# A change to a kernel

A Trainium2 kernel in Tile. Each change is traced through the code before it is run; then its result is given, and at the end why.

## The inputs

From the reference program:

~~~python
D_MODEL = 1024
BATCH = 1
SEQ = 512
DEPTH = 2
N_A_LAYERS = max(1, DEPTH // 2)
N_B_LAYERS = DEPTH - N_A_LAYERS
DIFF_HEADS = 8
DIFF_QK_DIM = 64
DIFF_V_DIM = 2 * DIFF_QK_DIM
T5_BUCKETS = 32
T5_MAX_DISTANCE = 128
MLA_HEADS = 16
MLA_QK_NOPE = 128
MLA_QK_ROPE = 64
MLA_V_DIM = 128
MLA_Q_LORA = 512
MLA_KV_LORA = 256
ROPE_BASE = 10000.0
D_FF = 2816
CONV_WIDTH = 3
PLE_DIM = 256
Q_BLOCK = 128
RMS_EPS = 1e-6
NEG_INF = -1e30
POS_OFFSET_MAX = 1024
DEPTH_2 = 1
HEAD_DIM = 64
NSA_HEADS = 8
NSA_KV_HEADS = 2
NSA_GROUP = NSA_HEADS // NSA_KV_HEADS
CMP_BLOCK = 32
CMP_STRIDE = 16
CMP_HIDDEN = 256
SLC_BLOCK = 64
N_SELECT = 16
WINDOW = 512
NSA_Q_BLOCK = 64
N_BRANCH = 3
CONV_CHANNELS = 256
CONV_WIDTH_2 = 31
GLA_HEADS = 4
GLA_KEY_DIM = 128
GLA_VALUE_DIM = 256
GLA_GATE_RANK = 16
GLA_TAU = 16.0
GLA_CHUNK = 64
REL_BUCKETS = 32
REL_MAX_DIST = 128
D_FF_2 = -(-8 * D_MODEL // (3 * 256)) * 256
EPS = 1e-6
NEG = -1e30
BIG = 1e30
D_IN = sum(IN_SPLITS)
def setup_inputs(seed=0):
    out = dict(first_inputs(seed))
    for name, value in second_inputs(seed + 1).items():
        if name != "x":
            out[name + "_2"] = value
    return out
def setup_inputs(seed=0):
    import zlib
    import numpy as np
    out = dict(_drawn_inputs(seed))
    spreads = {}
    factors = {'a_lam_k1': 8.0,
     'a_lam_q2': 8.0,
     'kv_norm': 4.376,
     'ckv_norm': 4.806,
     'k_nope_norm': 8.0,
     'k_pe_norm': 8.0,
     'b_cq_norm': 8.0,
     'b_q_nope_norm': 8.0,
     'b_q_pe_norm': 8.0,
     'ffn_conv_b': 3.396,
     'ple_norm': 5.78,
     'mix_norm_g_2': 2.68,
     'cmp_pos_k_2': 8.0,
     'cmp_w1_k_2': 3.303,
     'cmp_b1_k_2': 64.0,
     'cmp_w2_k_2': 3.269,
     'cmp_pos_v_2': 15.627,
     'cmp_b1_v_2': 64.0,
     'conv_b_2': 23.45,
     'conv_ln_g_2': 22.548,
     'conv_ln_b_2': 64.0,
     'gla_b_alpha_2': 8.0,
     'gla_norm_g_2': 7.083,
     'ple_norm_g_2': 200.0,
     'ffn_norm_g_2': 8.0,
     'p_2': 3.754,
     'ple_w_gate_2': 5.343,
     'ple_w_proj_2': 3.758}
    for name, (base, spread) in spreads.items():
        noise = np.random.default_rng([zlib.crc32(name.encode()), seed]).standard_normal(out[name].shape)
        drawn = base * np.exp(spread * noise) if base else spread * noise
        out[name] = jnp.asarray(drawn.astype(out[name].dtype))
    for name, factor in factors.items():
        out[name] = (out[name] * factor).astype(out[name].dtype)
    return out
~~~

## The kernel

This version passes the check below. Parts that the changes do not touch are left out, as marked.

~~~python
import math
from contextlib import ExitStack
import numpy as np
import concourse.bass as bass
import concourse.tile as tile
from concourse import mybir
from concourse.masks import make_identity
from concourse._compat import with_exitstack
F32 = mybir.dt.float32
F32R = mybir.dt.float32r
I32 = mybir.dt.int32
AF = mybir.ActivationFunctionType
ALU = mybir.AluOpType
AX = mybir.AxisListType
P = 128
S = 512
NT = S // P
RB = 2
WB = 4
HB = 12
A_ORDER = "p0 v0 p1 p2 p3 v1"
SBS = 4
WTS = 3
OBS = 6
BT_T = 2000.0
LANES_A = 4
CONV_GAP = 1000.0
LAT = 200.0
FAC = 1.0
MIX_ORDER = "conv b gla k q0 kv a q1 q2 q3"
SL = 1.0
D = 1024
EPS = 1e-6
LAM_INIT = 0.8 - 0.6 * math.exp(0.0)
NEG = -1e30
def t5_thresholds():
    return [b if b < 16 else math.ceil(16.0 * 8.0 ** ((b - 16) / 16.0) - 1e-9) for b in range(32)]
def const_onehot():
    thr = t5_thresholds()
    oh = np.zeros((33, 640), np.float32)
    for x in range(640):
        d = 511 - x
        if d < 0:
            oh[32, x] = 1.0
        else:
            oh[max(b for b in range(32) if thr[b] <= d), x] = 1.0
    return oh
def const_invf():
    f = np.float32
    return np.exp(f(-math.log(10000.0)) * np.arange(32, dtype=f) * f(2.0 / 64)).astype(f)
def consts():
    return {"c_onehot": const_onehot(), "c_invf": const_invf()}
class Flag:
    def __init__(self):
        self.done = False
class Order:
    def __init__(self):
        self.now, self.end, self.n, self.threads = 0.0, 0.0, 0, []
        self.bank = {}
        self.bank_at = {}
        self.ready = {}
    def add(self, gen, rank=1):
        self.n += 1
        self.threads.append([rank, self.n, gen, None])
        self.threads.sort(key=lambda j: (j[0], j[1]))
    def run(self, until=None):
        while self.threads and not (until is not None and until.done):
            nxt, wake = None, math.inf
            for j in self.threads:
                w = j[3]
                if w is None or (callable(w) and w()) or (isinstance(w, Flag) and w.done) or (
                        isinstance(w, float) and w <= self.now):
                    nxt = j
                    break
                if isinstance(w, float):
                    wake = min(wake, w)
            if nxt is None:
                assert wake < math.inf, "threads wait for each other"
                self.now = wake
                continue
            self.end = self.now
            try:
                nxt[3] = next(nxt[2])
            except StopIteration:
                self.threads.remove(nxt)
class Engine:
    def __init__(self, od, raw, fixed, word):
        self.od, self.raw, self.fixed, self.word, self.busy = od, raw, fixed, word, []
    def slot(self, start, cost):
        self.busy = [b for b in self.busy if b[1] > self.od.now]
        for i, (a, b) in enumerate(self.busy):
            if start + cost <= a:
                break
            start = max(start, b)
        self.busy.append((start, start + cost))
        self.busy.sort()
        return start + cost
    def __getattr__(self, name):
        fn, od = getattr(self.raw, name), self.od
        if "dma" in name:
            return fn
        def issue(*args, **kw):
            out = [kw["out"] if "out" in kw else args[0]] + ([kw["accum_out"]] if "accum_out" in kw else [])
            aps = [a for a in (*args, *kw.values()) if isinstance(a, bass.AP)]
            n = max(math.prod(a.shape[1:]) for a in aps)
            start = max([od.now] + [od.ready.get(a.tensor.name, 0.0) for a in aps[0 if "out" in kw else 1:]])
            end = self.slot(start, (self.fixed + self.word * n) * FAC) + LAT
            od.end = max(od.end, end)
            for a in out:
                od.ready[a.tensor.name] = end
            for a in aps:
                if a.tensor.name in od.bank:
                    od.bank[a.tensor.name] = end
            return fn(*args, **kw)
        return issue
class Issue:
    def __init__(self, od, nc):
        self.tensor, self.sync = nc.tensor, nc.sync
        self.vector = Engine(od, nc.vector, 70.0, 1.05)
        self.scalar = Engine(od, nc.scalar, 190.0, 0.75)
        self.gpsimd = Engine(od, nc.gpsimd, 350.0, 1.0)
class Slots:
    def __init__(self, n):
        self.n, self.used = n, 0
    def take(self, k=1):
        if self.used + k > self.n:
            yield lambda: self.used + k <= self.n
        self.used += k
    def give(self, k=1):
        self.used -= k
class Normed:
    def __init__(self):
        self.flag = [Flag() for _ in range(NT)]
class Model:
    def __init__(self, ctx, tc, I, O):
# ... lines 136 to 140 left out
        pool = lambda name, **k: ctx.enter_context(tc.tile_pool(name=name, **k))
# ... lines 142 to 148 left out
        self.ident = self.cp.tile([P, P], F32, name="ident", tag="ident")
        make_identity(tc.nc, self.ident)
        self.mhalf = self.cp.tile([P, 32], F32, name="mhalf", tag="mhalf")
        nc.gpsimd.memset(self.mhalf, -0.5)
        self.h = self.hp.tile([P, NT, D], F32, name="h", tag="h")
        self.X = [self.hp.tile([P, 8, S], F32R, name=f"X{i}", tag=f"X{i}") for i in range(2)]
    def x_at(self, k, t):
        return [y[:, k, t * P:(t + 1) * P] for y in self.X]
    def x_feat(self, k, c0, n):
        return [y[:, k, c0:c0 + n] for y in self.X]
    def phase(self, name, bufs=1, **k):
        return self.tc.tile_pool(name=name, bufs=bufs, reuse_waits="tile", **k)
    def uid(self, s):
        self.n += 1
        return f"{s}{self.n}"
    def ptile(self, tag):
        n = {"acc": 4, "tr": 2, "s": 2}[tag]
        t = self.ps.tile([P, 512], F32, name=self.uid(tag), tag=tag, bufs=n)
        ring = self.rings[tag]
        if len(ring) == n:
            ring.sort(key=lambda b: self.od.bank[b])
            self.od.bank_at[t.tensor.name] = self.od.bank.pop(ring.pop(0))
        ring.append(t.tensor.name)
        self.od.bank[t.tensor.name] = self.od.now
        return t
    def free(self, tag):
        ring = self.rings[tag]
        n = {"acc": 4, "tr": 2, "s": 2}[tag]
        return self.od.now if len(ring) < n else float(max(self.od.now, min(self.od.bank[b] for b in ring)))
    def bank(self, tag):
        while (at := self.free(tag)) > self.od.now:
            yield float(at)
    def sleep(self, ns):
        return self.od.now + SL * float(ns)
    def due(self, *aps):
        od = self.od
        return float(max([od.now] + [od.ready.get(a.tensor.name, 0.0) for a in aps]) if aps else od.end)
    @staticmethod
    def wait(*flags):
        for f in flags:
            while not f.done:
                yield f
    def after(self, fn, flag=None, rank=0):
        at = self.due()
        def gen():
            yield at
            yield from self.bank("tr")
            fn()
            if flag is not None:
                yield self.due()
                flag.done = True
        self.od.add(gen(), rank)
    def pe(self, out, cost):
        od, name = self.od, out.tensor.name
        od.now = max(od.now, od.bank_at.pop(name, 0.0)) + cost
        od.ready[name] = od.now + LAT
        if name in od.bank:
            od.bank[name] = od.now
        od.end = max(od.end, od.now)
    def mm(self, out, a, b, start, stop):
        n = math.prod(b.shape[1:])
        self.pe(out, max(0.4217 * n, 107.0) if b.dtype == F32R else max(1.687 * n, 213.0))
        self.nc.tensor.matmul(out, lhsT=a, rhs=b, start=start, stop=stop)
    def mm3(self, out, a, b, start, stop):
        self.mm(out, a[0], b[1], start, False)
        self.mm(out, a[0], b[0], False, False)
        self.mm(out, a[1], b[0], False, stop)
    def tr(self, out, src):
        self.pe(out, 109.0)
        self.nc.tensor.transpose(out, src, self.ident[:src.shape[0], :src.shape[0]])
    def transpose(self, src, n=4, tag="tr"):
        pt = self.ptile(tag).rearrange("p (n q) -> p n q", q=P)[:, :n, :]
        for j in range(n):
            self.tr(pt[:, j, :], src[:, j * P:(j + 1) * P])
        return pt
    def bcast_row(self, pool, src, n, tag, **k):
        t = pool.tile([P, n], F32, name=self.uid(tag), tag=tag, **k)
        self.nc.gpsimd.dma_start(t, src.partition_broadcast(P))
        return t
    def rstd(self, ss, n, dim, eps=EPS):
        nc = self.nc
        nc.vector.tensor_scalar(ss, ss, 1.0 / dim, eps, op0=ALU.mult, op1=ALU.add)
        nc.gpsimd.tensor_tensor(ss, ss, self.mhalf[: ss.shape[0], :n], op=ALU.pow)
        return ss
    def stat(self, shape, tag):
        return self.st.tile(shape, F32, name=self.uid(tag), tag=tag)
    def split(self, hi, lo, x):
        self.nc.scalar.activation(hi, x, AF.Copy)
        self.nc.vector.tensor_sub(lo, x, hi.bitcast(F32))
    def split_keys(self, hi, lo, rows):
        h = [slice(0, 64), slice(64, 128)]
        for e in range(2):
            for i in (e, 1 - e):
                self.nc.scalar.activation(hi[h[i], e, :], rows[e], AF.Copy)
            self.nc.vector.tensor_sub(lo[h[e], e, :], rows[e], hi[h[e], e, :].bitcast(F32))
    def split_halves(self, out, x, scale=1.0):
        h = [slice(0, 64), slice(64, 128)]
        for j in range(2):
            hi, lo = out[h[j], j, :], out[h[1 - j], j, :]
            self.nc.scalar.activation(hi, x[h[j], :], AF.Copy, scale=scale)
            self.nc.vector.scalar_tensor_tensor(lo, x[h[j], :], scale, hi.bitcast(F32), op0=ALU.mult, op1=ALU.subtract)
    def split_gain(self, hi, lo, x, g):
        self.nc.scalar.activation(hi, x, AF.Identity, scale=g)
        self.nc.vector.scalar_tensor_tensor(lo, x, g, hi.bitcast(F32), op0=ALU.mult, op1=ALU.subtract)
    def rows_T(self, out, rows):
# ... lines 254 to 256 left out
        raw = self.sc.tile([n, P], F32, name=self.uid("colr"), tag="colr", bufs=3)
# ... lines 258 to 269 left out
    def weight(self, n, parts, gain=None):
        nc = self.nc
        raw = self.wp.tile([P, 1024], F32, name=self.uid("wr"), tag="wr", bufs=RB)
        hi = self.wp.tile([P, 1024], F32R, name=self.uid("wh"), tag="wh", bufs=WB)
        lo = self.wp.tile([P, 1024], F32R, name=self.uid("wl"), tag="wl", bufs=WB)
# ... lines 275 to 286 left out
    def weight_cols(self, k0, m, pieces, gain=None):
        w = sum(p[2] for p in pieces)
        parts, at = [], 0
        for M, c0, n in pieces:
            parts.append((lambda r, at=at, n=n: r.rearrange("p (a w) -> p a w", w=w)[:, :, at:at + n],
                          M[k0 * P:(k0 + m) * P, c0:c0 + n].rearrange("(a p) n -> p a n", p=P)))
            at += n
        g = None if gain is None else [gain[:, k:k + 1] for k in range(k0, k0 + m)]
        return self.weight(m * w, parts, g)
# ... lines 296 to 300 left out
        def mms(t, u, hi, lo):
            for i in range(min(per, nk - u * per)):
                k = u * per + i
                self.mm3(ps[t][:, :n], lhs(k, t), (hi[:, i * n:(i + 1) * n], lo[:, i * n:(i + 1) * n]),
                         k == 0, k == nk - 1)
                yield
        def load(u):
            a = (u * per, min(per, nk - u * per), pieces)
            return unit(*a) if unit else self.weight_cols(*a, gain=gain)
# ... lines 310 to 333 left out
        def part(ps, u, cols, c):
            for a in range(per):
                k = u * per + a
                self.mm3(ps, [cols(y[:, a * w:(a + 1) * w]) for y in units[u]], self.x_feat(k, c * n, n), k == 0, k == 7)
                yield
# ... lines 339 to 380 left out
    def add_h(self, c0, then=None):
        def evac(t, ps):
            hs = self.h[:, t, c0:c0 + ps.shape[-1]]
            self.nc.vector.tensor_add(hs, hs, ps)
            if then is not None:
                then(t)
        return evac
    def normed(self):
        nc = self.nc
        x = Normed()
        def work(t):
            yield from self.xs.take()
            xn = self.sc.tile([P, D], F32, name=self.uid("xn"), tag="xn")
# ... lines 394 to 406 left out
    def rel_rows(self, pp, table, name):
        nc = self.nc
        tb = pp.tile([33, 8], F32, name=self.uid("tb"), tag="tb")
        nc.vector.memset(tb, NEG)
        nc.scalar.dma_start(tb[:32, :], table)
        oh = pp.tile([33, 640], F32, name=self.uid("oh"), tag="oh")
        nc.scalar.dma_start(oh, self.I["c_onehot"])
        rv = pp.tile([8, 640], F32, name=self.uid("rv"), tag="rv")
# ... lines 415 to 418 left out
        row = self.dp.tile([8, 640], F32, name=name, tag=name)
        nc.sync.dma_start(row, rv)
        return row
    def rel_fill(self, m, row):
        self.nc.sync.dma_start(m[:, :P * 640].rearrange("h (p x) -> p h x", x=640),
                               row.unsqueeze(0).broadcast_to([P, row.shape[0], 640]))
    def rel_tile(self, name, shape):
        return self.dp.tile([*shape, P * 644], F32, name=name, tag=name)
    @staticmethod
    def skew(m, c0, n):
        return m[:, 127 + c0:127 + c0 + P * 639].rearrange("h (p x) -> h p x", x=639)[:, :, :n]
    def pos_parts(self, T, raw, shape, tag=""):
        hi = T(shape, I32, tag + "p0")
        nc = self.tc.nc
        nc.vector.tensor_scalar(hi, raw, 12, None, op0=ALU.arith_shift_right)
        nc.vector.tensor_scalar(raw, raw, 4095, None, op0=ALU.bitwise_and)
        hf, lf = T(shape, F32, tag + "p1"), T(shape, F32, tag + "p2")
        nc.vector.tensor_copy(hf, hi)
        nc.vector.tensor_copy(lf, raw)
        return hf, lf
    def pos_test(self, la):
        nc = self.nc
        fi = la.tile([1, 1], I32, name="posfi", tag="posfi")
        with self.phase("pos0") as pp:
            T = lambda shape, dt, tag: pp.tile(shape, dt, name=self.uid(tag), tag=tag)
# ... lines 444 to 455 left out
    def bias_a(self, B, fi):
        nc, I, tc = self.nc, self.I, self.tc
        EV, EP, ES = mybir.EngineType.DVE, mybir.EngineType.Pool, mybir.EngineType.SP
        pos = I["positions"]
        with self.phase("pos") as pp:
            T = lambda shape, dt, tag: pp.tile(shape, dt, name=self.uid(tag), tag=tag)
# ... lines 462 to 502 left out
    def columns(self, first):
        I, cp = self.I, self.cp
        chunks = lambda v: v.rearrange("(c p) -> c p", p=P)
        if first:
            out = cp.tile([P, 16], F32, name="gcol1", tag="gcol1")
# ... lines 508 to 511 left out
        out = cp.tile([P, 66], F32, name="gcol2", tag="gcol2")
        heads = cp.tile([P, 3], F32, name="gcol4", tag="gcol4")
# ... lines 514 to 525 left out
        def second():
            yield from self.rows_T(heads, [I["a_q_norm"], I["a_k_norm"], I["a_sub_norm"]])
            for nm, f in (("a_q_norm", 0.125), ("a_sub_norm", 1.0 - LAM_INIT)):
                self.nc.vector.tensor_scalar(self.g[nm], self.g[nm], f, None, op0=ALU.mult)
        self.od.add(second(), 0)
        out1, rows1 = out, rows
        def third():
# ... lines 533 to 537 left out
            for l in range(2):
                w = cp.tile([P, 176], F32, name=f"cw{l}", tag=f"cw{l}")
# ... lines 540 to 542 left out
            out, rows, at = cp.tile([P, 104], F32, name="gcol3", tag="gcol3"), [], 0
            self.ccw, self.cpos, self.cb1 = [], [], []
            for c in range(2):
                self.ccw.append(out[:, at:at + 34])
                at += 34
                rows += [I["conv_w_2"][0][:, c * P:(c + 1) * P]] + [
                    I[k][:, c * P:(c + 1) * P] for k in ("conv_b_2", "conv_ln_g_2", "conv_ln_b_2")]
            for nm in "kv":
                self.cpos.append(out[:, at:at + 16])
                self.cb1.append(out[:, at + 16:at + 18])
# ... lines 553 to 557 left out
    def layer_a(self, nxt):
# ... lines 559 to 569 left out
        with self.phase("la") as pp:
            T1 = lambda name: pp.tile([P, 1], F32, name=name, tag=name)
            B = [self.rel_tile(f"biasB{i}", [1 + NT, 2]) for i in range(4)]
# ... lines 573 to 575 left out
            lt = pp.tile([P, 4, 64], F32, name="lt", tag="wT", bufs=WTS)
            for i, nm in enumerate(("a_lam_q1", "a_lam_k1", "a_lam_q2", "a_lam_k2")):
                nc.gpsimd.dma_start(lt[:, i, :], I[nm][0].partition_broadcast(P))
            ls = pp.tile([P, 2], F32, name="ls", tag="ls")
# ... lines 580 to 590 left out
            qk, vs, used = [], [None, None], [0] * 4
            made, done, begun, fB, pools = Flag(), Flag(), Flag(), Flag(), [pp]
            qns, obs, sbs, wts = Slots(3), Slots(OBS), Slots(SBS), Slots(WTS)
            unit = lambda k0, m, pieces: first.pop(0) if first else self.weight_cols(k0, m, pieces, ga)
            h = [slice(0, 64), slice(64, 128)]
            def pair(i):
# ... lines 597 to 602 left out
                q = pool.tile([P, 2, 2, S], F32R, name=self.uid("qs"), tag="qs")
                kh = pool.tile([P, 2, 2, S], F32R, name=self.uid("kh"), tag="kh")
                kl = pool.tile([P, 2, 2, S], F32R, name=self.uid("kl"), tag="kl")
# ... lines 606 to 608 left out
                def evac(t, ps):
                    yield from qns.take()
                    qn = pp.tile([P, 8, 64], F32, name=self.uid("qn"), tag="qn", bufs=3)
# ... lines 612 to 617 left out
                    def pe():
                        pt = self.transpose(qn.rearrange("p g d -> p (g d)"))
                        ts = slice(t * P, (t + 1) * P)
                        for c in range(2):
                            a, b = h[c], h[1 - c]
                            self.split_gain(q[a, c, :, ts], q[b, c, :, ts], pt[a, 0:2], qg[a])
                            self.split_gain(kh[a, c, :, ts], kl[a, c, :, ts], pt[a, 2:4], kg[a])
                            nc.gpsimd.tensor_copy(kh[b, c, :, ts], kh[a, c, :, ts])
                        qns.give()
# ... lines 627 to 629 left out
            def values(half):
                yield from self.wait(*([fB] if half else []))
                v = vs[half] = pools[half].tile([P, NT, 512], F32, name=self.uid("v"), tag="v")
                def evac_v(t, ps):
                    nc.scalar.activation(v[:, t, :], ps, AF.Copy)
                    fv[half][t].done = True
                yield from self.gemm_tok(self.x_at, 8, [(W, 2048 + half * 512, 512)], evac_v, lambda t: [], unit=unit)
            def produce():
                for job in A_ORDER.split():
                    yield from (pair if job[0] == "p" else values)(int(job[1]))
                made.done = True
                for c in range(2):
                    yield from self.gemm_tok(self.x_at, 4, [(Wo, c * 512, 512)], self.add_h(c * 512),
                                             lambda t: [fo[0][t]])
                yield from self.gemm_rows(lambda k, t: self.x_at(4 + k, t), 4,
                                          lambda c, k0: self.weight_cols(4 + k0, 2, [(Wo, c * 512, 512)]),
                                          lambda t: [fo[1][t]], nxt()[1])
                done.done = True
# ... lines 648 to 650 left out
            def fetch():
                for i, t in [(i, t) for i in range(4) for t in range(NT)]:
                    n = (t + 1) * P
                    if t == 0 and i < 3:
                        self.rel_fill(B[i + 1][0], row[2 * i + 2:2 * i + 4])
                    yield from self.xs.take()
                    bt = self.sc.tile([P, 2, S], F32, name=self.uid("xn"), tag="xn")
                    tile = B[i][bass.ds(which[0] * (t + 1), 1)].rearrange("o h x -> (o h) x")
                    nc.sync.dma_start(bt[:, :, :n], self.skew(tile, 384 - t * P, n).rearrange("h p n -> p h n"))
                    bias[i, t], left[i, t] = (bt, od.now + BT_T), 2
            def read(i, t):
                used[i] += 1
                left[i, t] -= 1
                if not left[i, t]:
                    self.xs.give()
            def lane():
                while steps:
                    i, t, j = steps.pop(0)
                    half = i // 2
                    yield from self.wait(fB, *fqk[i][:t + 1])
                    while (i, t) not in bias:
                        yield lambda: (i, t) in bias
                    bt, at = bias[i, t]
                    yield float(at)
                    if (half, t) not in os:
                        ob = os[half, t] = [None, 0, Flag()]
                        yield from obs.take()
                        ob[0] = pp.tile([P, 512], F32, name=self.uid("o"), tag="o", bufs=OBS)
                        ob[2].done = True
                    ob = os[half, t]
                    yield from self.wait(ob[2])
                    yield from self.attn_a(pp, bt[:, j], 2 * i + j, t, qk[i], read, vs, fv[half], ob[0], nlam, sbs, wts)
                    ob[1] += 1
                    if ob[1] == 4:
                        od.add(self.sub_norm(pp, ob[0], t, half, sg, made, fo[half][t], qns, obs), 0)
            od.add(produce(), 1)
            with self.phase("rel") as pr:
# ... lines 688 to 698 left out
    def sub_norm(self, pp, o, t, half, sg, ready, flag, qns, obs):
# ... lines 700 to 702 left out
        on = pp.tile([P, 4, P], F32, name=self.uid("on"), tag="qn", bufs=3)
# ... lines 704 to 716 left out
    def attn_a(self, pp, bt, h, qt, qk, read, vs, fv, o, nlam, sbs, wts):
# ... lines 718 to 721 left out
        sb = pp.tile([P, 2, S], F32, name=self.uid("sb"), tag="sb", bufs=SBS)
# ... lines 723 to 745 left out
        wT = pp.tile([P, NT, P], F32, name=self.uid("wT"), tag="wT", bufs=WTS)
# ... lines 747 to 754 left out
    def ffn_ple(self, x, token_of, src, combine, W_out, gain, p, w_gate, w_proj, ple_gain, nxt, name):
        nc, od = self.nc, self.od
        done = Flag()
        with self.phase(name) as pp:
            pT = [pp.tile([P, 2, S], F32R, name=self.uid("pT"), tag=f"pT{i}") for i in range(2)]
            pw = pp.tile([P, NT, D], F32, name=self.uid("pw"), tag="pw")
            fp, fw = [Flag() for _ in range(2)], [Flag() for _ in range(2)]
            def embed():
                for j in range(2):
                    raw = pp.tile([P, 2, 256], F32, name=self.uid("praw"), tag="praw", bufs=2)
                    nc.scalar.dma_start(raw, p[j * 256:(j + 1) * 256, :].rearrange("(t q) d -> q t d", q=P))
                    yield self.sleep(20000)
                    tp = self.ptile("tr").rearrange("p (k t q) -> p k t q", k=2, q=P)
                    for tt in range(2):
                        for k in range(2):
                            self.tr(tp[:, k, tt, :], raw[:, tt, k * P:(k + 1) * P])
                    d = [y[:, :, j * 256:(j + 1) * 256].rearrange("p k (t q) -> p k t q", q=P) for y in pT]
                    self.split(d[0], d[1], tp)
                od.add(project(), 2)
            def project():
                yield from self.wait(late)
                for c in range(2):
                    def evac(t, ps, c=c):
                        nc.scalar.activation(pw[:, t, c * 512:(c + 1) * 512], ps, AF.Copy)
                    yield from self.gemm_tok(lambda k, t: [y[:, k, t * P:(t + 1) * P] for y in pT], 2,
                                             [(w_proj, c * 512, 512)], evac, lambda t: [], tail=1)
                    fw[c].done = True
            late = Flag()
            def hidden(i, hid, a, g):
                y = combine(pp, i, a, g)
                hh = pp.tile([P, S], F32R, name=self.uid("hh"), tag="hh", bufs=HB)
                hl = pp.tile([P, S], F32R, name=self.uid("hl"), tag="hl", bufs=HB)
                self.split(hh, hl, y)
                hid.append((hh, hl))
            def units_of(tiles):
                w = len(tiles) * P
                cols = [(M, c0 + tiles[0] * P, w) for M, c0 in (src(0), src(1))]
                return [self.weight_cols(2 * u, 2, cols, gain) for u in range(4)]
            def part(ps, u, unit, tiles, j, c0, n):
                w = len(tiles) * P
                for a in range(2):
                    k = u * 2 + a
                    for which in range(2):
                        c = (a * 2 + which) * w + j * P
                        self.mm3(ps[which][:, c0:c0 + n], [y[:, c:c + P] for y in unit],
                                 self.x_feat(k, c0, n), k == 0, k == 7)
                        yield
            def main():
# ... lines 803 to 840 left out
                for c in range(2):
                    if c == 1:
                        nx = nxt(pp)
                    def evac(t, ps, c=c):
                        sl = slice(c * 512, (c + 1) * 512)
                        y = pp.tile([P, 512], F32, name=self.uid("sg"), tag="sg", bufs=2)
                        nc.scalar.activation(y, ps, AF.Sigmoid)
                        nc.vector.tensor_mul(y, y, pw[:, t, sl])
                        nc.vector.tensor_add(self.h[:, t, sl], self.h[:, t, sl], y)
                        if c == 1:
                            nx[1](t)
# ... lines 852 to 858 left out
    def conv_ffn(self, l):
        nc, I, cw = self.nc, self.I, self.cw[l]
        def combine(pp, i, psa, psg):
            c = []
            for which, ps in ((0, psa), (1, psg)):
                m = which * 22 + i
                y = pp.tile([P, S], F32, name=self.uid("cv"), tag=f"cv{which}", bufs=2)
# ... lines 866 to 875 left out
    def glu_ffn(self):
        nc, I = self.nc, self.I
        def combine(pp, i, psg, psu):
            y = pp.tile([P, S], F32, name=self.uid("gl"), tag="gl", bufs=2)
            nc.scalar.activation(y, psg, AF.Silu)
            nc.vector.tensor_mul(y, y, psu)
            return y
        Ws = (I["ffn_w_gate_2"][0], I["ffn_w_up_2"][0])
        return (lambda which: (Ws[which], 0)), combine, I["ffn_w_down_2"][0]
    def rope_tables(self, pool):
        nc, I = self.nc, self.I
        T = lambda name, dt=F32: pool.tile([P, NT, 32], dt, name=self.uid(name), tag=name)
        raw = pool.tile([P, NT], I32, name="rpos", tag="rpos")
        nc.gpsimd.dma_start(raw, I["positions"].rearrange("o (t p) -> p (o t)", p=P))
        pf = pool.tile([P, NT], F32, name="rposf", tag="rposf")
# ... lines 891 to 913 left out
    def rope_gain(self, pool, cos, sin, g, tag):
        nc = self.nc
        A = pool.tile([P, NT, 2, 32], F32, name=self.uid(tag), tag=tag + "A")
        Bt = pool.tile([P, NT, 2, 32], F32, name=self.uid(tag), tag=tag + "B")
        gb = lambda a: g[:, a * 32:(a + 1) * 32].unsqueeze(1).broadcast_to([P, NT, 32])
        for a in range(2):
            nc.vector.tensor_mul(A[:, :, a, :], cos, gb(a))
            nc.vector.tensor_mul(Bt[:, :, a, :], sin, gb(1 - a))
        nc.vector.tensor_scalar(Bt[:, :, 0, :], Bt[:, :, 0, :], -1.0, None, op0=ALU.mult)
        return A, Bt
    def layer_b(self, x, nxt):
# ... lines 925 to 927 left out
        with self.phase("lb") as pp:
            self.rows_c = self.rel_tile("rowsC", [8])
            kg, qg = self.g["k_nope_norm"], self.g["b_q_nope_norm"]
            mask = pp.tile([P, S], F32, name="mask", tag="mask")
# ... lines 932 to 934 left out
            ckvT = [pp.tile([P, 2, S], F32R, name=f"ckvT{i}", tag=f"ckvT{i}") for i in range(2)]
            kpeT = [pp.tile([P, S], F32R, name=f"kpeT{i}", tag=f"kpeT{i}") for i in range(2)]
            fkv, fcq = flags(NT), flags(NT)
            cns, kns, rots, wts, sbs = Slots(2), Slots(3), Slots(1), Slots(2), Slots(3)
            with self.phase("lb0") as p0:
# ... lines 940 to 948 left out
                def evac_dkv(t, ps):
                    yield from cns.take()
                    ss = self.stat([P, 2], "ss2")
                    junk = p0.tile([P, 512], F32, name=self.uid("junk"), tag="junk", bufs=2)
# ... lines 953 to 956 left out
                    cn = p0.tile([P, 256], F32, name=self.uid("cn"), tag="cn", bufs=2)
                    nc.vector.scalar_tensor_tensor(cn, ps[:, :256], ss[:, 0:1], gckv, op0=ALU.mult, op1=ALU.mult)
                    u = p0.tile([P, 2, 32], F32, name=self.uid("kx"), tag="kx", bufs=2)
                    y = p0.tile([P, 2, 2, 32], F32, name=self.uid("ky"), tag="ky", bufs=2)
                    z = p0.tile([P, 2, 32], F32, name=self.uid("kz"), tag="kz", bufs=2)
# ... lines 962 to 968 left out
                    def pe():
                        sl = slice(t * P, (t + 1) * P)
                        self.split(ckvT[0][:, :, sl], ckvT[1][:, :, sl], self.transpose(cn, 2))
                        tp = self.transpose(y.rearrange("p a b d -> p (a b d)"), 1)
                        self.split(kpeT[0][:, sl], kpeT[1][:, sl], tp[:, 0, :])
                        cns.give()
                    self.after(pe, fkv[t])
                def evac_dq(t, ps):
                    ss = self.stat([P, 1], "ss")
                    junk = p0.tile([P, 512], F32, name=self.uid("junk"), tag="junk", bufs=2)
                    nc.scalar.activation(junk, ps, AF.Square, accum_out=ss)
                    self.rstd(ss, 1, 512)
                    cq = pp.tile([P, 512], F32, name=self.uid("cq"), tag="cq", bufs=4)
                    nc.vector.scalar_tensor_tensor(cq, ps, ss, gcq, op0=ALU.mult, op1=ALU.mult)
                    def pe():
                        dst = [y[:, :4, t * P:(t + 1) * P] for y in self.X]
                        self.split(dst[0], dst[1], self.transpose(cq))
                    self.after(pe, fcq[t])
                def down():
                    yield from self.gemm_tok(self.x_at, 8, [(I["w_dkv"], 0, 320)], evac_dkv, lambda t: [x.flag[t]],
                                             tail=4, gain=self.g["kv_norm", 0])
                    yield from self.gemm_tok(self.x_at, 8, [(I["b_w_dq"][0], 0, 512)], evac_dq, lambda t: [],
                                             gain=self.g["attn_norm", 1])
                    ready.done = True
# ... lines 993 to 998 left out
            with self.phase("lb1") as p1:
                made = [flags(2 * NT + 1) for _ in range(8)]
                ended = [flags(2) for _ in range(8)]
                chunk, oxs, done = {}, {}, Flag()
                def produce():
                    for ch in range(8):
                        if ch >= 2:
                            yield from self.wait(*ended[ch - 2])
                        if ch == 0:
                            yield from self.wait(*fkv, *fcq)
                        if ch == 4:
                            self.rel_fill(self.rows_c, row)
                        chunk[ch] = [None, None]
                        yield from self.mla_kv(p1, ch, lckv, kg, chunk[ch], made[ch][:NT], kns)
                        yield from self.mla_q(p1, ch, self.x_at, qg, qA, qB, chunk[ch], made[ch][NT:], kns, rots)
                def lane():
                    while heads:
                        ch, j = heads.pop(0)
                        g = ch // 2
                        yield from self.wait(*made[ch])
                        if g >= 2:
                            yield from self.wait(wo[g - 2])
                        if g not in oxs:
                            oxs[g] = [y[:, 4:, :] for y in self.X] if g % 2 == 0 else (
                                p1.tile([P, 4, S], F32R, name=self.uid("oxh"), tag="oxh"),
                                p1.tile([P, 4, S], F32R, name=self.uid("oxl"), tag="oxl"))
                        yield from self.attn_b(p1, j, chunk[ch], kpeT, mask, [y[:, (ch % 2) * 2 + j, :] for y in oxs[g]],
                                               ended[ch][j], wts, sbs)
# ... lines 1027 to 1046 left out
    def mla_kv(self, pp, ch, lhs, kg, out, made, kns):
        nc = self.nc
        kT = pp.tile([P, 2, S], F32, name=self.uid("kT"), tag="kT", bufs=2)
        v = pp.tile([P, NT, 2, P], F32, name=self.uid("v"), tag="v", bufs=2)
        out[0] = (kT, v)
        def evac(t, ps):
# ... lines 1053 to 1055 left out
            sq = pp.tile([P, 2, P], F32, name=self.uid("sq"), tag="sq", bufs=2)
# ... lines 1057 to 1060 left out
            kn = pp.tile([P, 2, P], F32, name=self.uid("kn"), tag="kn", bufs=3)
            nc.vector.tensor_mul(kn, p4[:, :, 0, :], ss.unsqueeze(2).broadcast_to([P, 2, P]))
            def pe():
                tp = self.transpose(kn.rearrange("p h d -> p (h d)"), 2)
                nc.scalar.activation(kT[:, :, t * P:(t + 1) * P], tp, AF.Identity, scale=kg)
                kns.give()
            self.after(pe, made[t])
        yield from self.gemm_tok(lhs, 2, [(self.I["w_ukv"], ch * 512, 512)], evac, lambda t: [], tail=1)
    def mla_q(self, pp, ch, lhs, qg, qA, qB, out, made, kns, rots):
        nc = self.nc
        qT = pp.tile([P, 2, S], F32, name=self.uid("qT"), tag="qT", bufs=2)
        qpT = pp.tile([P, 2, S], F32R, name=self.uid("qpT"), tag="qpT", bufs=2)
        pe_ = pp.tile([P, NT, 2, 64], F32, name=self.uid("pe"), tag="pe", bufs=2)
        out[1] = (qT, qpT)
        def evac(t, ps):
            yield from kns.take()
            p3 = ps.rearrange("p (h d) -> p h d", h=2)
            sq = pp.tile([P, 2, 192], F32, name=self.uid("sq"), tag="sq", bufs=2)
# ... lines 1079 to 1084 left out
            qn = pp.tile([P, 2, P], F32, name=self.uid("qn"), tag="kn", bufs=3)
            nc.vector.tensor_mul(qn, p3[:, :, :P], ss[:, 0, :].unsqueeze(2).broadcast_to([P, 2, P]))
            nc.vector.tensor_mul(pe_[:, t], p3[:, :, P:], ss[:, 1, :].unsqueeze(2).broadcast_to([P, 2, 64]))
            def pe():
                tp = self.transpose(qn.rearrange("p h d -> p (h d)"), 2)
                nc.scalar.activation(qT[:, :, t * P:(t + 1) * P], tp, AF.Identity, scale=qg)
                kns.give()
            self.after(pe, made[t])
        yield from self.gemm_tok(lhs, 4, [(self.I["b_w_uq"][0], ch * 384, 384)], evac, lambda t: [], tail=2)
        yield from rots.take()
        rot = pp.tile([P, NT, 2, 64], F32, name=self.uid("rot"), tag="rot", bufs=1)
        sw = pp.tile([P, NT, 2, 64], F32, name=self.uid("sw"), tag="sw", bufs=1)
# ... lines 1097 to 1102 left out
        def pe2():
            pt = self.transpose(rot.rearrange("p t h d -> p (t h d)"))
            self.split_halves(qpT, pt.rearrange("p t q -> p (t q)"))
            rots.give()
        self.after(pe2, made[NT])
    def attn_b(self, pp, j, made, kpeT, mask, out, ended, wts, sbs):
        nc = self.nc
        (kT, v), (qT, qpT) = made
        at = (0, 1, 3, 6)
        yield from wts.take()
        wT = pp.tile([P, 10, P], F32, name=self.uid("wT"), tag="wT", bufs=2)
        for qt in range(NT):
# ... lines 1115 to 1122 left out
            sb = pp.tile([P, S], F32, name=self.uid("sb"), tag="sb", bufs=3)
# ... lines 1124 to 1146 left out
    def mixer(self, x, nxt):
# ... lines 1148 to 1151 left out
        with self.phase("mx") as pp:
            T = lambda shape, name, dt=F32: pp.tile(shape, dt, name=name, tag=name)
# ... lines 1154 to 1169 left out
            nc.gpsimd.memset(self.diag, 0.0)
            made, done_c, done_v, done_y, done = fl(), fl(), fl(), fl(), fl()
            def ev_tb(t, ps):
                nc.scalar.activation(gv[:, t, :], ps[:, :256], AF.Copy)
                nc.vector.tensor_copy(ga[:, t, :16], ps[:, 256:272])
                nc.vector.tensor_copy(gr[:, t, :P], ps[:, 272:400])
            def ev_g(j, ps):
                if j:
                    nc.scalar.activation(gqk[1], ps, AF.Copy)
                    return
                for c in range(2):
                    nc.scalar.activation(gqk[0][:, :, 2 * c, :],
                                         ps.rearrange("p (t c w) -> p t c w", c=2, w=64)[:, :, c, :], AF.Copy)
            def ev_cu(j, ps, ts):
                if j < 2:
                    nc.scalar.activation(cy[:, j, ts], ps, AF.Sigmoid)
                else:
                    nc.vector.tensor_mul(hc[:, j - 2, 30 + ts.start:30 + ts.stop], cy[:, j - 2, ts], ps)
            def ev_ta(t, ps):
                for e in range(2):
                    nc.scalar.activation(vals[:, t:t + 5:4, 2 * e, :],
                                         ps[:, :2 * P].rearrange("p (b e d) -> p b e d", e=2, d=64)[:, :, e, :], AF.Copy)
                nc.scalar.activation(gate[:, t, :], ps[:, 2 * P:2 * P + 24], AF.Sigmoid)
                nc.vector.tensor_copy(gr[:, t, P:], ps[:, 280:408])
            def ev_k(j, ps):
                self.split_keys(kh[j], kl[j], [ps[e * 64:(e + 1) * 64, :] for e in range(2)])
            fq, qs = [fl() for _ in range(4)], Slots(3)
            def query(t):
                yield from (qs if t < 3 else self.xs).take()
                parts = [(lambda r, e=e: r.rearrange("p (k e d) -> p k e d", e=2, d=64)[:, :, e, :],
                          W[:, e * 256 + t * 64:e * 256 + t * 64 + 64].rearrange("(k p) d -> p k d", p=P))
                         for e in range(2)]
                yield from self.wu.take()
                units = [self.weight(1024, parts, [gm[:, k:k + 1] for k in range(8)])]
                qT[t] = (pp.tile([P, 2, S], F32R, name=self.uid("nq"), tag="nq", bufs=3) if t < 3 else
                         self.sc.tile([P, 2, S], F32R, name=self.uid("nq"), tag="xn"))
                yield from self.gemm_feat(x, units, P, [blk(0)], lambda j, ps: self.split_halves(qT[t], ps, 0.125))
                fq[t].done = True
            with self.phase("mxc") as pc:
                X2 = [pc.tile([P, 2, S], F32, name=f"X2{i}", tag=f"X2{i}") for i in range(2)]
                cmp, first = [fl(), fl()], fl()
                def ev_kv(j, ps):
                    for hk in range(2):
                        src = ps[hk * 64:(hk + 1) * 64, :]
                        nc.scalar.activation(X2[j][:64, hk, :], src, AF.Copy)
                        nc.vector.tensor_copy(X2[j][64:, hk, :S - 1], src[:, 1:])
                    od.add(self.compress(pc, j, X2[j], kc, vals, cmp[j]), 0)
                def feat(pieces, per, order, evac, cut=1):
                    w = sum(p[2] for p in pieces)
                    yield from self.wu.take(8 // per)
                    units = [self.weight_cols(per * u, per, pieces, gm) for u in range(8 // per)]
                    yield from self.gemm_feat(x, units, w, [blk(i) for i in order], evac, cut)
                def proj_a():
                    yield from self.gemm_tok(self.x_at, 8, [(W, 896, 128), (W, 1152, 152), (W, 2472, 128)], ev_ta,
                                             lambda t: [x.flag[t]], tail=4, gain=gm)
                    gates.done = True
                    g0 = gate[:, 0, :].rearrange("p (h b) -> p h b", b=3)[:, :, 0]
                    nc.gpsimd.affine_select(out=g0, in_=g0, pattern=[[0, 8]], base=-31, channel_multiplier=1,
                                            compare_op=ALU.is_ge, fill=0.0)
                def proj_b():
                    yield from self.gemm_tok(self.x_at, 8, [(W, 2072, 400)], ev_tb, lambda t: [x.flag[t]], tail=4, gain=gm)
                def proj_conv():
                    yield from feat([(W, 1304, 512)], 2, (2, 3, 0, 1), ev_cu, 2)
                    od.add(self.conformer1(hc, cy, done_v), 0)
                    od.add(conv(), 0)
                def proj_gla():
                    yield from feat([(W, 1816, 256)], 4, (0, 1), ev_g)
                    od.add(self.gla(pp, gqk, gv, ga, gr, gates, done_c), 0)
                def proj_k():
                    yield from feat([(W, 768, 128), (W, 1024, 128)], 4, (0, 1), ev_k)
                    ready.done = True
                def proj_kv():
                    yield from feat([(W, 512, 256)], 4, (0, 1), ev_kv)
                def conv():
                    yield from self.wait(done_v)
                    yield from self.conformer2(pp, cy)
                    yield from self.wait(made)
                    self.split(*[y[:, 4:6, :] for y in self.X], cy)
                    done_y.done = True
                def project():
                    for job in MIX_ORDER.split():
                        yield from query(int(job[1])) if job[0] == "q" else {
                            "a": proj_a, "b": proj_b, "conv": proj_conv, "gla": proj_gla, "k": proj_k, "kv": proj_kv}[job]()
                    made.done = True
                def begin():
                    yield from self.wait(*cmp, ready, fq[0])
                    first.done = True
                ready, gates = fl(), fl()
                od.add(project(), 1)
                od.add(begin(), 0)
                od.run(first)
            with self.phase("mxn") as pn:
                head, left, fy, fo = {}, [2] * 4, [fl() for _ in range(4)], [fl(), fl()]
                def lane(t0, e):
                    for t in (t0, t0 + 2):
                        yield from self.wait(fq[t], *([made] if t >= 2 else []))
                        if t not in head:
                            hd = head[t] = [fl()]
                            yield from heads.take()
                            yield from self.acc.take()
                            hd += [self.ptile("acc"), [], *self.nsa_bias(pn, t)]
                            hd[0].done = True
                        yield from self.wait(head[t][0])
                        T2, cB = head[t][3:]
                        yield from self.cr.take()
                        yield from self.bank("s")
                        sc = self.nsa_c(pn, t, e, qT[t], kc, cB, gate)
                        ready = fl()
                        od.add(self.nsa_cv(sc, self.padded(vals[:, 8], e), head[t][1:3], ready), 0)
                        for qt in range(NT):
                            yield from self.nsa(pn, t, e, qt, qT[t], kh, kl, vals, T2, gate, head[t][1:3], ready)
                        left[t] -= 1
                        if left[t] == 0:
                            (qs if t < 3 else self.xs).give()
                            heads.give()
                            yield from self.wait(made)
                            self.split(*[y[:, t, :] for y in self.X], head[t][1])
                            self.acc.give()
                            fy[t].done = True
                def others():
                    yield from self.wait(made, done_c)
                    for t in range(NT):
                        ts = slice(t * P, (t + 1) * P)
                        yield from self.bank("tr")
                        self.split(*[y[:, 6:, ts] for y in self.X], self.transpose(gr[:, t, :], 2))
                        yield
                    yield from self.wait(done_y)
                    for c in range(2):
                        yield from self.gemm_tok(lambda k, t: self.x_at(4 + k, t), 4, [(Wo[512:, :], c * 512, 512)],
                                                 self.add_h(c * 512), lambda t: [])
                    fo[0].done = True
                def unit(k0, m, pieces):
                    c0, parts = pieces[0][1], []
                    for e in range(2):
                        parts.append((lambda r, e=e: r.rearrange("p (a w) -> p a w", w=512)[e * 64:(e + 1) * 64],
                                      Wo[e * 256 + k0 * 64:e * 256 + (k0 + m) * 64, c0:c0 + 512]
                                      .rearrange("(a p) n -> p a n", p=64)))
                    return self.weight(m * 512, parts)
                def out(g):
                    yield from self.wait(*fy[2 * g:2 * g + 2], *fo[:g * 2])
                    token = nxt()[1] if g else lambda t: None
                    yield from self.gemm_rows(lambda k, t: self.x_at(2 * g + k, t), 2,
                                              lambda c, k0: unit(2 * g + k0, 2, [(Wo, c * 512, 512)]),
                                              lambda t: [], token)
                    (fo[1], done)[g].done = True
                self.nw, heads = Slots(2), Slots(2)
                for t in range(2):
                    for e in range(2):
                        od.add(lane(t, e), 0)
                od.add(others(), 1)
                od.add(out(0), 2)
                od.add(out(1), 2)
                od.run(done)
    def nsa_bias(self, pn, t):
        nc = self.nc
        T2 = pn.tile([P, 2, S], F32, name=self.uid("T2"), tag="T2", bufs=2)
        nc.sync.dma_start(T2, self.skew(self.rows_c, 0, S)[t::4].rearrange("h p c -> p h c"))
        cB = pn.tile([P, 2, NT, 32], F32, name=self.uid("cB"), tag="cB", bufs=2)
        nc.gpsimd.memset(cB, NEG)
        t16 = T2.rearrange("p h (n s) -> p h n s", s=16)
        for q in range(NT):
            a = 31 + 128 * q
            cnt = (511 - a) // 16 + 1
            nc.vector.tensor_copy(cB[:, :, NT - 1 - q, :cnt], t16[:, :, a // 16:a // 16 + cnt, a % 16])
        return T2, cB
    def compress(self, pc, i, X2, kc, vals, flag):
        nc, I = self.nc, self.I
        nm = "kv"[i]
        pos, b1 = self.cpos[i], self.cb1[i]
        w2 = pc.tile([P, 2, P], F32, name=self.uid("w2"), tag="w2", bufs=2)
        for e in range(2):
            nc.scalar.dma_start(w2[:, :, e * 64:(e + 1) * 64],
                                I[f"cmp_w2_{nm}_2"][0].rearrange("(c p) d -> p c d", p=P))
        Xp = pc.tile([P, 16, 2, 31], F32, name=self.uid("Xp"), tag="Xp", bufs=2)
        v = X2.rearrange("p k (n r two) -> p two r k n", r=8, two=2)[:, 0]
        for a in range(2):
            nc.vector.tensor_add(
                Xp[:, a * 8:(a + 1) * 8], v[:, :, :, a:a + 31],
                pos[:, a * 8:(a + 1) * 8].unsqueeze(2).unsqueeze(3).broadcast_to([P, 8, 2, 31]))
        w1 = I[f"cmp_w1_{nm}_2"][0].rearrange("(r p) n -> p r n", p=P)
        ws = []
        hs = pc.tile([P, 2, 2, 32], F32, name=self.uid("hs"), tag="hs", bufs=2)
# ... lines 1352 to 1357 left out
        for q in range(4):
            w = pc.tile([P, 4, 256], F32, name=self.uid("w1"), tag="w1", bufs=3)
# ... lines 1360 to 1368 left out
        if i:
            hs4 = pc.tile([P, 2, 2, P], F32, name=self.uid("hs4"), tag="hs4")
# ... lines 1371 to 1386 left out
    def nsa_c(self, pp, t, e, qT, kc, cB, gate):
# ... lines 1388 to 1397 left out
        sc = self.sc.tile([P, P], F32, name=self.uid("nsc"), tag="colr", bufs=3)
# ... lines 1399 to 1409 left out
    def padded(y, e):
        return y[:, e:e + 2, :].rearrange("p a d -> p (a d)")
# ... lines 1412 to 1427 left out
    def nsa(self, pp, t, e, qt, qT, kh, kl, vals, T2, gate, out, ready):
# ... lines 1429 to 1431 left out
        sb = pp.tile([P, 2, S], F32, name=self.uid("nsb"), tag="nsb", bufs=4)
# ... lines 1433 to 1453 left out
        for br in range(2):
            yield from self.bank("tr")
            pt = self.transpose(sb[:, br, :n], qt + 1)
            wT = pp.tile([P, NT, P], F32, name=self.uid("wT"), tag="wT", bufs=4)
# ... lines 1458 to 1470 left out
    def gla(self, pp, gqk, gv, ga, gr, gates, flag):
        nc, I = self.nc, self.I
        T = lambda shape, tag, dt=F32, **k: pp.tile(shape, dt, name=self.uid(tag), tag=tag, **k)
        U = T([P, P], "U")
# ... lines 1475 to 1526 left out
        gg = self.bcast_row(pp, I["gla_norm_g_2"][0], 256, "gs4")
        yield from self.wait(gates)
        nc.scalar.activation(gr, gr, AF.Silu)
        nc.vector.tensor_mul(gr, gr, gg.unsqueeze(1).broadcast_to([P, NT, 256]))
# ... lines 1531 to 1575 left out
    def conformer1(self, hc, y, flag):
        nc, cw = self.nc, self.ccw
        for j in range(31):
            for c in range(2):
                if j == 0:
                    nc.scalar.activation(y[:, c, :], hc[:, c, 30:], AF.Identity, bias=cw[c][:, 31:32],
                                         scale=cw[c][:, 30:31])
                else:
                    nc.vector.scalar_tensor_tensor(y[:, c, :], hc[:, c, j - 1:j - 1 + S], cw[c][:, j - 1:j], y[:, c, :],
                                                   op0=ALU.mult, op1=ALU.add)
                yield self.sleep(CONV_GAP)
        flag.done = True
    def conformer2(self, pp, y):
        nc, cw = self.nc, self.ccw
        lns = {}
        two = pp.tile([P, 2, 256], F32, name="cln", tag="hc")
# ... lines 1592 to 1615 left out
    def load_x(self, tiles):
        for t in tiles:
            self.nc.sync.dma_start(self.h[:, t, :], self.I["x"][0, t * P:(t + 1) * P, :])
    def last_norm(self, pp):
        nc = self.nc
        g = self.bcast_row(pp, self.I["final_norm_g_2"], D, "fgain")
        def token(t):
            ss = self.stat([P, 2], "ssh")
            xn = self.sc.tile([P, D], F32, name=self.uid("xn"), tag="xn")
# ... lines 1625 to 1642 left out
    def nxt(name):
        def go(pp=None):
            at[name] = m.normed()
            return at[name]
        return go
# ... lines 1648 to 1657 left out
_INS = [
# ... lines 1659 to 1668 left out
def kernel(**inputs):
# ... lines 1670 to 1674 left out
    I = {n: nc.dram_tensor(n, a.shape, mybir.dt.from_np(a.dtype), kind="ExternalInput").ap()
         for n, a in arrays.items()}
    O = {"out": nc.dram_tensor("out", (1, S, D), F32, kind="ExternalOutput").ap()}
# ... lines 1678 to 1682 left out
~~~

## The check

Each version is built for the chip and then run in the instruction-level simulator with its race detector on. The run must end, and the outputs must be finite and agree with the reference within bounds. A version can fail by a data race, a semaphore race, a deadlock, NaN or inf, wrong values, a read of memory that it has not written, or a refusal by the build. The simulator fills memory that was never written with NaN and refuses most reads of bytes that still belong to an earlier tile. Tile gives a tile its slot at its first write; tiles of one tag take their slots in the order in which the code first writes them, while other ready work may be reordered; a deadlock over slots is found when the kernel is built. The race detector takes semaphore waits and drains, with what follows from them, as order. Queue order serves between TensorE's matmuls and transposes, except in the row-tile case below; on another engine it does not order a compute instruction's write after an earlier compute instruction's read, whatever the distance. It also counts as data races, when nothing orders them, two engines on one PSUM bank and 32-partition quadrant, reads included; two matmuls from different row tiles of one tiling mode into one bank and quadrant; and two Pool instructions in which different Q7 cores both read or both write the same 16 partitions, the cores being counted from each operand's start partition. A wait on an engine's compute instruction covers its earlier compute instructions. Most reads of SBUF or PSUM bytes last written under another tensor's name are refused, padding included.

## Change 1, to the kernel above

~~~diff
--- before.py
+++ after.py
@@ -27,7 +27,7 @@
 CONV_GAP = 1000.0
 LAT = 200.0
 FAC = 1.0
-MIX_ORDER = "conv b gla k q0 kv a q1 q2 q3"
+MIX_ORDER = "conv kv k q0 b a gla q1 q2 q3"
 SL = 1.0
 D = 1024
 EPS = 1e-6
~~~

### Trace

1. There is one hunk: `MIX_ORDER` goes from "conv b gla k q0 kv a q1 q2 q3" to "conv kv k q0 b a gla q1 q2 q3". No shape, tag, pool or index changes. What moves is the issue order of the jobs in `project()`: `kv` goes from sixth to second, `k` from fourth to third, `q0` from fifth to fourth, `b` from second to fifth, `a` from seventh to sixth and `gla` from third to seventh. Touched are X2, `vals`, `gate`, `gv`, `ga`, `gr`, `gqk`, `kh`/`kl`, `qT[0]`, the weight slots `self.wu` and the "acc" banks.

2. Does any job now run before its own data? `proj_gla` starts `self.gla(pp, gqk, gv, ga, gr, gates, done_c)`. Its `gv`, `ga` and the first half of `gr` come from `ev_tb` in job b, still ahead of gla. The second half of `gr` comes from `ev_ta` in job a, now also ahead, and `yield from self.wait(gates)` covers it in either order. This closes.

3. Is conv harmed? It stays first. `conformer1` is added in `proj_conv`, `conv()` waits for `done_v`, and its write into X waits for `made`, so no later projection loses its x. This closes too.

4. Does the pool `mxc` close while still in use? Its visible users are X2, filled by `ev_kv`, and the `compress` tiles. `begin()` does `yield from self.wait(*cmp, ready, fq[0])`, and `od.run(first)` leaves the pool only after that. Jobs b, a and gla allocate nothing from `pc` in the printed lines, so they may run after it closes.

5. What does `first` now guarantee? It needs kv (through both compressions), k (`ready`) and q0 (`fq[0]`). In the old order job a follows kv directly, so it is issued while `compress` runs. In the new order all three conditions come from jobs 2 to 4, ahead of b and a. `gates` is not among the flags.

6. What does the lane then read? For t = 0: `yield from self.wait(fq[t], *([made] if t >= 2 else []))`, so neither `made` nor `gates` is awaited. It goes on to `self.nsa_c(pn, t, e, qT[t], kc, cB, gate)` and then `self.nsa(..., vals, T2, gate, ...)`. The `ready` passed there is a fresh flag for `nsa_cv`, not the one from k. `gate` is written by `nc.scalar.activation(gate[:, t, :], ..., AF.Sigmoid)` in `ev_ta`, and `vals[:, t:t+5:4, ...]` in the same evacuation. No printed flag ties the lane to job a. Tile orders a read only after writes already issued, so a later write cannot feed it.

7. Does timing in `Order` nevertheless put a first? By `mm`, one 512-column F32R matmul is 216 ns. Job k costs 2 blocks × 8 × 3 × 216 = 10.4 us and q0 costs 5.2 us. Job b costs 4 × 8 × 3 × 169 = 16.2 us, and a, with 408 columns, about 16.5 us. After kv the old order needs about 16.5 us of project work before `gate` is complete; the new one needs about 48 us. `compress` and `begin` are rank 0 and project is rank 1, so compression takes the PE whenever it can. Each compression, if it has about 32 matmuls at the 213 ns floor, takes near 7 us of PE, plus waits in the left-out lines. It probably ends during k, q0 or b. The body of `compress` is partly left out, so this is likely, not certain.

8. Can bank slots hold the lane back? It does `yield from self.acc.take()`, and b may hold the acc slots. When b returns some, the rank 0 lane is polled before project and may take one ahead of job a. It returns it only after `yield from self.wait(made)`, and `made` needs job a. If `gemm_tok` takes all four slots at once, that would be a standstill. `gemm_tok` is left out, so this stays a second possibility.

9. How does the early read show? `gate` has no printed initial write, and the t = 0 lane would read its bytes before any producer has been issued. The simulator then meets memory never written by that tile. Any preset part of `vals` would give wrong numbers instead, but `gate` is used from the first head.

10. Weighing: steps 2 to 4 close. Steps 5 to 7 leave `gate` and `vals` ordered only by estimated time, and the reorder triples the project work after kv before `gate` is complete. The forecast is a read of unwritten memory by the first t = 0 lane, with a deadlock over acc slots as the lesser alternative. A pass would require compression to outlast b and a.

Verdict before the run: it reads memory that it has not written, or goes out of bounds (chance of passing: 24 in 100).

### Result

The version read memory that it had not written, or went out of bounds.

~~~text
RuntimeError: Attempt to read data for sbuf tensor gate_15339 (id: 1840) accessed memory that's potentially conflicting with
  - pT2100_12142 (line 759, id: 1477)
~~~

## Trying a fix

Steps 6 and 9 found this fault: `gate_15339` is read before job a has written it, while its bytes last belonged to `pT2100_12142`. The repair must make each lane wait for `gates`, set after `ev_ta` has filled `gate` and `vals`; waiting before `heads` and `acc` are taken holds no slot.

~~~diff
--- before.py
+++ after.py
@@ -1263,5 +1263,5 @@
                 def lane(t0, e):
                     for t in (t0, t0 + 2):
-                        yield from self.wait(fq[t], *([made] if t >= 2 else []))
+                        yield from self.wait(fq[t], gates, *([made] if t >= 2 else []))
                         if t not in head:
                             hd = head[t] = [fl()]
~~~

`gates.done` and the `affine_select` on `gate` come in one stretch without a yield, so a lane that resumes issues its reads after every writer of `gate`, and Tile can order them. No tile is added and `MIX_ORDER` stays. Job a needs no lane, so the wait closes no cycle. What remains is `gla`, now running beside the lanes: its left-out slot use or a Pool race could still fail, which looks less likely than a pass. Chance of passing: 77 in 100.

The patched version passed the check.

The run confirms that a lane waiting for `gates` passes the check; the patched version was not run on a chip. The patch cures the fault: the `gate` and `vals` writers are traced first. That every evacuation precedes `gates` rests on the left-out `gemm_tok`, as the try assumed unsaid. `MIX_ORDER` stays; given up is starting t = 0 heads during b and a. The try's "must make each lane wait" is too strict: the t = 1 lanes already wait for `fq[1]`, which q1 sets after job a, and `begin()` could wait for `gates` instead; no run tried that.

## Why change 1 failed

The deciding rule is the check's: most reads of bytes that still belong to an earlier tile are refused, and Tile can order a read only after writes already traced.

Before the change job a directly followed kv, and `compress` apparently outlasted it; no flag protected the lane. On a chip (not run) the lane would take stale SBUF bytes as gates, since, as the refusal shows, the read is issued before the write.

The trace in hindsight. The forecast was right. Steps 5 and 6 decided it, and both hold. Step 7 recounts to 10.4 + 5.2 + 16.2 + 16.5 = 48.3 us against 16.5, but its compression time leans on left-out lines of `compress`; the result settles that compression ended too early. Step 8 was a guess about `gemm_tok` and the size of `self.acc`: the read was reached, so no standstill stopped this build. In the patched version a t = 0 lane waits for `gates` before it takes an acc slot, so it cannot block job b or job a.

To carry over. When jobs of a cooperative generator scheduler are reordered, check for every consumer thread that program order or a flag, rather than estimated time, makes every write that a read needs be issued before that read.
